# A change to a kernel

A Trainium2 kernel in raw Bass. Each change is traced through the code before it is run; then its result is given, and at the end why.

## The inputs

From the reference program:

~~~python
D_MODEL = 1024
BATCH = 1
SEQ = 512
DEPTH = 1
GRID_W = 64
PLE_DIM = 256
ATT_HEADS = 8
ATT_KV_HEADS = 2
HEAD_DIM = 128
Q_BLOCK = 128
ROPE_THETA = 10000.0
DN_HEADS = 8
DN_DK = 128
DN_DV = 128
CONV_K = 5
CHUNK = 64
EPS = 1e-6
ATT_W = ATT_HEADS * HEAD_DIM
KV_W = ATT_KV_HEADS * HEAD_DIM
DN_KW = DN_HEADS * DN_DK
DN_VW = DN_HEADS * DN_DV
IN_SIZES = (ATT_W, KV_W, KV_W, ATT_W,
            DN_KW, DN_KW, DN_VW, 2 * DN_HEADS, 2 * DN_HEADS, DN_VW,
            D_MODEL, D_MODEL)
IN_W = ATT_W + 2 * KV_W + ATT_W + 2 * DN_KW + DN_VW + 4 * DN_HEADS + DN_VW + 2 * D_MODEL
CTX_LEN = 256
GLA_HEADS = 4
GLA_DK = 64
GLA_DV = 128
GLA_WIDTH = GLA_HEADS * GLA_DV
GATE_RANK = 16
GATE_NORMALIZER = 16.0
POOL_WINDOWS = (2, 4, 8, 16)
POOL_GROUP = 128
POOL_WIDTH = POOL_GROUP * len(POOL_WINDOWS)
MIX_WIDTH = GLA_WIDTH + POOL_WIDTH
Q_COLS = GLA_HEADS * GLA_DK
K_COLS = GLA_HEADS * GLA_DK
V_COLS = GLA_WIDTH
G_COLS = GLA_WIDTH
A_COLS = 2 * GATE_RANK
OFF_K = Q_COLS
def setup_inputs(seed=0):
    out = dict(first_inputs(seed))
    for name, value in second_inputs(seed + 1).items():
        if name != "x":
            out[name + "_2"] = value
    return out
def setup_inputs(seed=0):
    import zlib
    import numpy as np
    out = dict(_drawn_inputs(seed))
    spreads = {}
    factors = {'q_norm': 7.639,
     'k_norm': 8.0,
     'ple_norm': 3.0,
     'norm1_g_2': 3.633,
     'b_decay_2': 3.991,
     'gla_norm_g_2': 23.201,
     'pool_scale_2': 15.747,
     'dn_norm': 5.037,
     'norm_post': 3.817,
     'norm2_g_2': 8.0}
    for name, (base, spread) in spreads.items():
        noise = np.random.default_rng([zlib.crc32(name.encode()), seed]).standard_normal(out[name].shape)
        drawn = base * np.exp(spread * noise) if base else spread * noise
        out[name] = __import__('jax').numpy.asarray(drawn.astype(out[name].dtype))
    for name, factor in factors.items():
        out[name] = (out[name] * factor).astype(out[name].dtype)
    return out
~~~

## The kernel

This version passes the check below. Parts that the changes do not touch are left out, as marked.

~~~python
import itertools
from contextlib import ExitStack
import numpy as np
import concourse.bass as bass
from concourse import mybir
F32 = mybir.dt.float32
U32 = mybir.dt.uint32
ALU = mybir.AluOpType
ACT = mybir.ActivationFunctionType
AXX = mybir.AxisListType.X
P = 128
SEQ, DM = 512, 1024
NT = SEQ // P
KC = DM // P
# ... lines 15 to 24 left out
H2, DK2, DV2 = 4, 64, 128
# ... lines 26 to 37 left out
WC = 256
CK = 64
NCK = SEQ // CK
C_ID, C_ONE, C_EPS = 0, 128, 256
C_SEL = C_EPS + 4
# ... lines 43 to 176 left out
        self.i, self.per, self.at = None, {}, None
# ... lines 178 to 182 left out
    def did(self, ins, sem=None, also=()):
        sem = self.chain if sem is None else sem
        ins.then_inc(sem, 1)
        self.raised[sem] = self.raised.get(sem, 0) + 1
        self.eng.wait_ge(sem, self.value(self.raised, sem))
        for s in also:
            self.raise_(s)
# ... lines 190 to 196 left out
    def need(self, sem, n=1):
        self.followed[sem] = self.followed.get(sem, 0) + n
        self.eng.wait_ge(sem, self.value(self.followed, sem))
# ... lines 200 to 208 left out
        self.at = (dict(self.raised), dict(self.followed))
# ... lines 210 to 212 left out
        for table, before in ((self.raised, self.at[0]), (self.followed, self.at[1])):
# ... lines 214 to 218 left out
def build(nc, a, out, dumps):
    ctx = ExitStack()
    with ctx:
        def sb(name, *shape):
            return ctx.enter_context(nc.sbuf_tensor(name, [P, *shape], F32))
        def sem(name):
            return ctx.enter_context(nc.semaphore(name))
        const = sb("const", C_N)
        ident = const[:, C_ID:C_ID + P]
# ... lines 228 to 238 left out
        fold = const[:, C_SEL:C_SEL + 32]
# ... lines 240 to 246 left out
        ss = small[:, 0:64]
# ... lines 248 to 263 left out
        top = [0]
        def at(off, *shape):
            n = int(np.prod(shape))
            assert off + n <= ARENA, (off, n)
            top[0] = off + n
            v = arena[:, off:off + n]
            if len(shape) == 1:
                return v
            names = "abcde"[:len(shape)]
            return v.rearrange(f"p ({' '.join(names)}) -> p {' '.join(names)}",
                               **{k: s for k, s in zip(names[1:], shape[1:])})
        K = 256
# ... lines 276 to 293 left out
        top[0] = B + 76 * K
# ... lines 295 to 325 left out
        top[0] = D + 16 * K
# ... lines 327 to 367 left out
        ctxt = at(B + 56 * K, NTC, DM)
        rowv = at(B + 80 * K, DM)
        rowv2 = at(top[0], DM)
        tmpB = at(top[0], 2, SEQ)
        junk = at(top[0], DM)
        xn = at(B + 16 * K, NT, DM)
# ... lines 374 to 376 left out
        g2T = at(B + 8 * K, H2, SEQ)
        catT = at(B + 16 * K, KC, SEQ)
# ... lines 379 to 385 left out
        la_at = top[0] = top[0] + DM
        la = at(top[0], NT + NTC, 512)
        G = top[0]
        pm = at(G, 2, NT, SEQ)
        pmT = at(top[0], 2, SEQ)
        top[0] = G + 2048
        kst_at = top[0]
        kst = at(top[0], NT + NTC, 512)
        sq4 = at(top[0], H2, SEQ)
        top[0] -= H2 * SEQ
# ... lines 396 to 403 left out
        scm01, scm23 = at(G, 4, SEQ), at(B + 66 * K, 4, SEQ)
        scm = [scm01[:, n] for n in range(4)] + [scm23[:, n] for n in range(4)]
# ... lines 406 to 410 left out
        zab = at(24 * K, 4, 512)
        rr = zab[:, 0]
        zabs = [zab[:, n] for n in range(4)] + [at(B + 16 * K, 2, 512)[:, n] for n in range(2)]
        x3 = x1
        x3n = at(B, NT, DM)
        h3T = h2T
        rowf = at(B + 16 * K, DM)
        rowg = at(B + 20 * K, DM)
        xg = at(B + 24 * K, 2, DM)
# ... lines 420 to 434 left out
        assert top[0] <= 24 * K
        lshift = at(ARENA - NG - NE, NG + NE)
        xe = at(24 * K, 2, KC, P)
        yb = at(0, 2, DM)
# ... lines 439 to 442 left out
        wout01 = at(top[0], 2, 2, DM)
# ... lines 444 to 446 left out
        ewt = at(top[0], NT, 2)
        slot_f = at(top[0], NT, 2)
        tmax = at(top[0], 16)
        turns_u = at(top[0], 2).bitcast(U32)
        index = at(top[0], ROUNDS * NP + 4).bitcast(U32)
        y_index = at(top[0], ROUNDS * NP).bitcast(U32)
# ... lines 453 to 459 stand in the diff
        win = [win01[:, 0], win01[:, 1], wslot01[:, :, :].rearrange("p a (c n) -> p (a c) n", n=2 * DE),
               at(Y, KC, 2 * DE), at(B, KC, 2 * DE), at(B + 32 * K, KC, 2 * DE)]
        top[0] = Y + KC * 2 * DE
        wout = [wout01[:, 0], wout01[:, 1], at(top[0], 2, DM), at(top[0], 2, DM)]
        assert top[0] <= after_ygat
        top[0] = after_ygat
# ... lines 466 to 468 left out
        wout += [at(top[0], 2, DM), at(16 * K, 2, DM)]
        dummy = const[:, 0:DM]
        wout_early = {(0, 0): gtrow[:, :], (0, 1): const[:, C_HEAD:C_HEAD + DM]}
# ... lines 472 to 484 left out
        def end_banks(t):
            return (psv, psv, pss, pss)[t][:, 2 * (t % 2):2 * (t % 2) + 2, :]
        def scratch(name, *shape):
            return nc.dram_tensor(name, list(shape), F32, kind="Internal").ap()
        xn_dram = scratch("xn_dram", SEQ + 1, DM)
        mix_dram = scratch("mix_dram", P * KC * SEQ)
        y_dram = scratch("y_dram", 2 * SEQ + 1, DM)
        x3_dram = scratch("x3_dram", SEQ, DM)
        gs_dram = scratch("gs_dram", 2, DM)
        psv = ctx.enter_context(nc.psum_tensor("psv", [P, 4, 512], F32))
        pss = ctx.enter_context(nc.psum_tensor("pss", [P, 4, 512], F32))
        names = """chain_v chain_s chain_p phase full_v free_v full_s free_s ld_const ld_vecs ld_rope
# ... lines 497 to 502 left out
            sprev_ready sc_ready o2_ready sq2_ready rt2_ready cat_ready x3_raw x3_ready h3_ready lg_ready
            lexp_ready ld_out half_win win_used wout_used ld_gs yb_ready hidT_ready sil_ready hid_ready out_ready picked_ready icol_ready rows_saved first_ready
# ... lines 505 to 531 left out
        slot_of, before, turn_of, last = [], [], [], {}
# ... lines 533 to 543 left out
        at_key = {key: n for n, (key, _, _, _) in enumerate(weights)}
        def slot_view(n):
            _, _, kc, m = weights[n]
# ... lines 547 to 555 left out
        assert FREED == 4 * HALF
# ... lines 557 to 580 left out
                steps.append(("ada_rows", i))
            if i in (5, 19):
                steps.append(("ada_turn", i))
        S_ATT = 2 + 1 + 8 + 4 + 8
        V_TURN = 9 + NT + 1 + 2
        score_job = {}
        for what, i in steps:
# ... lines 588 to 594 stand in the diff
        SEVEN = [("qkv", 0), ("qkv", 2), ("qkv", 4),
                 ("ga", 0), ("ga", 2), ("bra", 0), ("bra", 2),
                 ("dz", 0), ("dz", 2), ("gd", 0), ("gd", 2), ("brd", 0), ("brd", 2),
                 ("wo", 0), ("wo", 2), ("pleg", 0), ("pleg", 2),
                 ("kv2", 0), ("vp2", 0), ("g2", 0), ("qp2", 0)]
        V_ATT = V_TURN + NH * NT
        SEVEN_JOB = [2, 5, 8, V_ATT, V_ATT + 3, V_ATT + 6, V_ATT + 9, V_ON, V_ON + 3, V_ON + 14, V_ON + 17, V_ON + 20, V_ON + 23,
# ... lines 602 to 628 left out
        def chunk(q, x):
            c = NCK - 1 - q if x else q
            return slice(c * CK, (c + 1) * CK)
        HX = [slice(0, CK), slice(CK, P)]
        def off_block(g, x):
            lower = x == g
            i, j = (32, 0) if lower else (0, 32)
            return slice(x * CK + i, x * CK + i + 32), slice(x * CK + j, x * CK + j + 32), j, i
# ... lines 637 to 642 left out
        def spread(v, n=P):
            return v.unsqueeze(2).broadcast_to([P, v.shape[1], n])
        def over(v, m):
            return v.unsqueeze(1).broadcast_to([P, m, v.shape[1]])
        def by4(v):
            return v.rearrange("p (h n) -> p h n", h=4)
        S_NORM = 219
# ... lines 650 to 657 left out
        def state_at(d, m2, n):
            if n < 4:
                return swork[:, n % 2, d, m2, :]
# ... lines 661 to 663 left out
            return sprev[:, d, m2, 2 * t + u, :]
        def scale_rows(eng, L, V, g):
            for x in range(2):
                o = inv_N[HX[x], g, :, :]
                b = inv_b[HX[x], g, :]
                rows_ = b.unsqueeze(2).broadcast_to([CK, 32, 32]) if x == g else b.unsqueeze(1).broadcast_to([CK, 32, 32])
# ... lines 670 to 674 left out
        def eliminate(L, V, g, j):
            m, w = 31 - j, j + 1
            t = inv_p[g][:, 0:m * w].rearrange("p (i c) -> p i c", c=w)
            L.did(V.tensor_tensor(t, inv_N[:, g, j + 1:32, j:j + 1].broadcast_to([P, m, w]),
                                  inv_X[:, g, j:j + 1, 0:w].broadcast_to([P, m, w]), ALU.mult))
# ... lines 680 to 689 left out
        def _(pe):
            L = Lane(pe, None)
            jobs = {"v": 0, "s": 0}
# ... lines 693 to 695 left out
            def bank(r):
                n = jobs[r]
                if n >= 4:
                    pe.wait_ge(s["free_" + r], n - 3)
                jobs[r] += 1
                return banks[r][:, n % 4, :]
# ... lines 702 to 780 left out
            def turn_chunks(v):
# ... lines 782 to 785 left out
                m.then_inc(s["full_s"], 1)
# ... lines 787 to 790 left out
            def ada_rows():
# ... lines 792 to 797 left out
                m.then_inc(s["full_s"], 1)
                used("s", ("ada", ada[0]), ("ada", ada[0] + 1))
                ada[0] += 2
            def ada_turn():
# ... lines 802 to 806 left out
                m.then_inc(s["full_s"], 1)
# ... lines 808 to 815 left out
            m.then_inc(s["full_s"], 1)
# ... lines 817 to 820 left out
            m.then_inc(s["full_s"], 1)
# ... lines 822 to 835 left out
            strips(bank("s"), w, hT, SEQ).then_inc(s["full_s"], 1)
# ... lines 837 to 866 left out
            for what, i in steps:
                h, t = divmod(i, NT)
                if what == "scores":
                    mm(bank("s"), qkT[:, h, t * P:(t + 1) * P], qkT[:, NH + h // (NH // NKV), :], start=True,
                       stop=True).then_inc(s["full_s"], 1)
# ... lines 872 to 878 left out
                elif what == "head":
                    L.need(s["pT_ready"], NT)
                    kv = 1280 + (i // (NH // NKV)) * HD
                    product(bank("s"), [(atok[:, k, kv:kv + HD], pT[:, i % 2, k, :]) for k in range(NT)])\
                        .then_inc(s["full_s"], 1)
# ... lines 884 to 909 left out
            def off_first(n):
# ... lines 911 to 914 left out
                for h in range(NH):
                    for x in range(2):
                        ib, jb, jc, _ = off_block(g, x)
                        m = mm(o[jb, h * 32:(h + 1) * 32], dC[ib, h, jc:jc + 32], TTb[ib, g, q * 8 + h, :], start=True,
                               stop=True)
                m.then_inc(s["full_s"], 1)
            def off_second(n):
# ... lines 922 to 924 left out
                for h in range(NH):
                    for x in range(2):
                        _, jb, _, _ = off_block(g, x)
                        m = mm(o[jb, h * 32:(h + 1) * 32], T32[jb, g, q * 8 + h, :], dZ[jb, h, :], start=True, stop=True)
                m.then_inc(s["full_s"], 1)
# ... lines 930 to 937 left out
            def new_values(n, hg):
# ... lines 939 to 948 left out
                m.then_inc(s["full_s"], 1)
# ... lines 950 to 968 left out
            for j in range(24 + 2):
# ... lines 970 to 988 left out
                if 0 <= i < 16:
# ... lines 990 to 994 left out
                    m.then_inc(s["full_s"], 1)
# ... lines 996 to 1002 left out
                if j in KK_AT:
                    pe.wait_ge(s["silu_ready"], NH)
                    for q in KK_AT[j]:
# ... lines 1006 to 1010 left out
                        m.then_inc(s["full_s"], 1)
# ... lines 1012 to 1112 left out
            for g in range(4 + 1):
# ... lines 1114 to 1119 left out
                if g >= 1:
                    L.need(s["mT_ready"])
                    o = bank("s")
                    mm(o, wpool[:, g - 1, :], pmT[:, (g - 1) % 2, :], start=True, stop=True)\
                        .then_inc(s["full_s"], 1)
# ... lines 1125 to 1127 left out
            for d in range(2):
                for m2 in range(2):
                    col = d * 256 + m2 * P
# ... lines 1131 to 1133 left out
                    m.then_inc(s["full_s"], 1)
# ... lines 1135 to 1137 left out
                    m.then_inc(s["full_s"], 1)
            for t in range(NT + NTC):
# ... lines 1140 to 1143 left out
                m.then_inc(s["full_s"], 1)
            def gate_row(c0):
                o = bank("s")
                for c in range(4):
                    m = mm(o[:, c * P:(c + 1) * P], mod[:, 16 + c0 + c, 0:1].broadcast_to([P, P]), ident,
                           start=True, stop=True)
                m.then_inc(s["full_s"], 1)
            L.need(s["kst_ready"], NT + NTC)
            L.need(s["k2_ready"])
            for n in range(12):
                if n in (3, 5):
                    gate_row(0 if n == 3 else 4)
                if n == 9:
                    pe.wait_ge(s["ld_wrt"], 32)
                    o = bank("s")
                    product(o[:, 0:NG + NE], [(mod[:, 24 + c, 0:1].broadcast_to([P, P]), wrt[:, c, :])
                                              for c in range(KC)]).then_inc(s["full_s"], 1)
                for d in range(2):
                    t, u = chunk_at(d, n)
                    o = bank("v")
                    tok = slice(u * CH2, (u + 1) * CH2)
                    for m2 in range(2):
                        for hh in range(2):
                            h = 2 * m2 + hh
                            m = mm(o[HX[hh], m2 * P:(m2 + 1) * P], kst[tok, t, d * 256 + h * 64:d * 256 + (h + 1) * 64],
                                   v2[tok, t, h * P:(h + 1) * P], start=True, stop=True)
                    m.then_inc(s["full_v"], 1)
                if n % 2 == 0 and n < 2 * H2:
                    m2, d = divmod(n // 2, 2)
# ... lines 1173 to 1175 left out
                    for t in range(NT):
                        tk = slice(t * P, (t + 1) * P)
                        m = [mm(o[hh][:, tk], kb[HX[hh], d, m2, tk], qb[HX[hh], d, m2, tk], start=True, stop=True)
# ... lines 1179 to 1181 left out
            L.need(s["sc_ready"], 2 * H2)
            L.need(s["sprev_ready"])
            for m2 in range(2):
                o = [bank("s"), bank("s")]
                for d in range(2):
                    for hh in range(2):
                        h = 2 * m2 + hh
                        for t in range(NT):
                            tk = slice(t * P, (t + 1) * P)
                            mm(o[hh][:, tk], v2[:, t, h * P:(h + 1) * P], scm[2 * h + d][:, tk],
                               start=(d == 0 and t == 0), stop=False, skip_group_check=True)
                    for c in range(8):
                        ck = slice(c * CH2, (c + 1) * CH2)
                        m = [mm(o[hh][:, ck], sprev[HX[hh], d, m2, c, :], qb[HX[hh], d, m2, ck], start=False,
                                stop=(d == 1 and c == 7), skip_group_check=True) for hh in range(2)]
                for hh in range(2):
                    m[hh].then_inc(s["full_s"], 1)
            products_by["attention", 0] = jobs["s"]
            wo2 = [slot(("wo2", 0)), slot(("wo2", 1))] + wo23
# ... lines 1201 to 1204 left out
                for c in range(KC):
                    if c == KC // 2:
                        L.need(s["half_ready"])
                    m = mm(o[:, 0:NG + NE], h3T[:, c, t * P:(t + 1) * P], wrt[:, c, :], start=(c == 0),
                           stop=(c == KC - 1))
                m.then_inc(s["full_v"], 1)
# ... lines 1211 to 1242 stand in the diff
                if t == NT - 1:
                    used("v", ("wo2", 0), ("wo2", 1))
                turn_x3(t - 1)
                for b in range(2, 4):
                    token_tile("v", wo2[b], t, catT)
                if t == NT - 1:
# ... lines 1249 to 1268 left out
            for c0 in (0, 4):
                o = bank("s")
                for c in range(4):
                    m = mm(o[:, c * P:(c + 1) * P], mod[:, 40 + c0 + c, 0:1].broadcast_to([P, P]), ident,
                           start=True, stop=True)
                m.then_inc(s["full_s"], 1)
# ... lines 1275 to 1282 left out
            m.then_inc(s["full_s"], 1)
            def turn_xg(o, k, h):
                for c in range(4):
                    m = tr(o[:, c * P:(c + 1) * P], xg[:, k, h * 4 + c::KC], ident)
                m.then_inc(s["full_v"], 1)
            def first_half(o, k, w, freed, second_half_ready, before):
# ... lines 1289 to 1298 left out
                m.then_inc(s["full_s"], 1)
            def turn_hid(o, k, before):
                for c in range(2):
                    m = tr(o[:, c * P:(c + 1) * P], hid[:, k, c::2], ident)
                    if before and c == 0:
                        m.then_inc(s[before], 1)
                m.then_inc(s["full_s"], 1)
            def second_half(banks_, k, n, before):
                for c0, o in zip((0, 512), banks_):
                    for c in range(2):
                        for x in range(2):
                            m = mm(o[x * CAP:(x + 1) * CAP, :], hidT[:, k, c, x * CAP:(x + 1) * CAP],
                                   wout_home(n, x, c)[:, c0:c0 + 512], start=(c == 0), stop=(c == 1))
                            if before and c0 == c == x == 0:
                                m.then_inc(s[before], 1)
                    m.then_inc(s["full_v"], 1)
            assert jobs["s"] % 4 == S_MOE, jobs["s"]
            v0, s0 = jobs["v"], jobs["s"]
            rounds = rounds_of(pe)
            with pe.Fori(0, rounds) as r:
# ... lines 1319 to 1324 left out
                def sbank():
                    n = s0 + round_s[0]
                    round_s[0] += 1
                    pe.wait_ge(s["free_s"], r * (2 * NP) + (n - 3))
                    return pss[:, n % 4, :]
                def turn_pair(n):
                    k = n % 2
                    pe.wait_ge(s[f"xg_k{k}"], r * (HALF * 16) + 16 * (n // 2 + 1))
                    for h in range(2):
                        turn_xg(vbank(), k, h)
                def first(n, before, between=lambda: None):
# ... lines 1336 to 1400 left out
        def _(sp):
            issued = [0]
            def load(dst, src, name):
                sp.dma_start(dst, src).then_inc(s[name], 16)
            def stream_to(key):
                while True:
                    n = issued[0]
                    k, src, _, _ = weights[n]
# ... lines 1409 to 1415 left out
            def load_win(n, x, part=0, parts=1):
                k = n % RING
                c = slice(part * KC // parts, (part + 1) * KC // parts)
                sp.dma_start(win[2 * k + x][:, c, :], win_src[n, x][:, c, :]).then_inc(s["ld_win", k], 16)
            def load_win_halves(n):
                k = n % RING
                for h, signal in ((0, s["half_win"]), (1, s["ld_win", k])):
                    c = slice(h * KC // 2, (h + 1) * KC // 2)
                    for x in range(2):
                        sp.dma_start(win[2 * k + x][:, c, :], win_src[n, x][:, c, :]).then_inc(signal, 16)
            def load_wout(n, x):
                k = n % RING
                sp.dma_start(wout[2 * k + x], wout_src[n, x]).then_inc(s["ld_wout", k], 16)
            def load_wout_early(x, c):
                sp.dma_start(wout_early[x, c], wout_src[RING, x][:, c, :]).then_inc(s["ld_pm", 0], 16)
            def save(t):
                sp.wait_ge(s["x3_ready"], t + 1)
                sp.dma_start(xn_dram[t * P:(t + 1) * P, :], x3n[:, t, :]).then_inc(s["ld_tile", t], 16)
                sp.dma_start(x3_dram[t * P:(t + 1) * P, :], x3[:, t, :]).then_inc(s["ld_tile", t], 16)
            def third_pair(t):
                sp.wait_ge(s["ld_tile", t], 48)
                sp.wait_ge(s["half_ready"], 2 * NT + NTC + t + 1)
                for x in range(2):
                    load_win(2, x, t, NT)
# ... lines 1440 to 1443 left out
            load(const[:, C_HEAD:], a["c_masks"][:, C_HEAD:], "ld_const")
            load(rope, a["c_rope"], "ld_rope")
            load(qkn[:, 0, :], a["q_norm"].partition_broadcast(P), "ld_rope")
            load(qkn[:, 1, :], a["k_norm"].partition_broadcast(P), "ld_rope")
            load(gpar[:, 0, :], a["a_log"].rearrange("a d h -> a (d h)").partition_broadcast(P), "ld_res")
            load(gpar[:, 1, :], a["dt_bias"].rearrange("a d h -> a (d h)").partition_broadcast(P), "ld_res")
            stream_to(("qkv", 3))
            sp.wait_ge(s["zeroed"], 2)
            load(y_dram[0:2 * SEQ, :].rearrange("(p r) (h n) -> p (r h) n", p=P, h=2),
                 arow.rearrange("p a n -> p (a n)").unsqueeze(1).broadcast_to([P, 16, 2 * WC]), "rows_saved")
# ... lines 1454 to 1456 left out
            for t in range(NTC):
                load(ctxt[:, t, :], a["ctx_2"][0, t * P:(t + 1) * P, :], "ld_ctx")
            load(mixT.rearrange("p c n -> p (c n)"), mix_dram.rearrange("(p n) -> p n", p=P), "mix_kept")
            load(rowv, a["norm_post"].partition_broadcast(P), "ld_res")
            load(rowv2, a["ple_norm"].partition_broadcast(P), "ld_res")
            stream_to(("gd", 3))
            load(pinT, a["p_t"], "ld_p")
            stream_to(("brd", 3))
            for t in range(NT):
                load(x1[:, t, :], a["x"][0, t * P:(t + 1) * P, :], "ld_res")
            load(wa2, a["w_a2"].rearrange("p (c n) -> p c n", n=32), "ld_p")
            stream_to(("vp2", 1))
            await_stage(sp, 4)
            load(bdec, a["b_decay_2"].rearrange("a d k -> a (d k)").partition_broadcast(P), "ld_small")
# ... lines 1471 to 1474 left out
            load(wpool, a["w_pool_2"][0].rearrange("g c d -> c g d"), "ld_small")
# ... lines 1476 to 1478 left out
            for q in range(4):
                for d in range(2):
                    load(wdec[32 * q + RANK * d:32 * q + RANK * (d + 1), d * 256:(d + 1) * 256],
# ... lines 1482 to 1486 left out
            stream_to(("wo2", 1))
            sp.wait_ge(s["ld_gs"], 32)
            load(gsp[:, :, :], gs_dram.rearrange("a (p c) -> p a c", p=P), "ld_gs")
            load(wrt[:, :, 0:4], a["w_router_group_2"][0].rearrange("(c p) n -> p c n", p=P), "ld_wrt")
            load(wrt[:, :, 4:36], a["w_router_expert_2"][0].rearrange("(c p) n -> p c n", p=P), "ld_wrt")
            sp.wait_ge(s["kst_ready"], NT + NTC)
            load(wo23[0], wo23_src[0], "ld_small")
            sp.wait_ge(s["sprev_ready"], 1)
            load(wo23[1], wo23_src[1], "ld_small")
            sp.wait_ge(s["full_s"], products_by["attention", 0])
# ... lines 1497 to 1502 stand in the diff
            r, many = products_by["block", len(weights) - 1]
# ... lines 1504 to 1519 stand in the diff
            for x, c in wout_early:
                load_wout_early(x, c)
            load(rowf, a["final_norm_g_2"].rearrange("(a n) -> a n", a=1).partition_broadcast(P), "ld_rowf")
            sp.wait_ge(s["lexp_ready"], 4)
            sp.wait_ge(s["turns_ready"], 2)
            load_wout(2, 1)
            rounds = rounds_of(sp)
            with sp.Fori(0, rounds) as r:
                def next_win(n):
                    for part in range(pieces[n]):
# ... lines 1530 to 1532 left out
                        else:
                            for x in range(2):
                                load_win(n, x, part, pieces[n])
                def next_wout(n, used):
                    sp.wait_ge(s["wout_used"], r * NP + used)
                    for x in range(2):
                        if n != RING or (x, 0) not in wout_early:
                            load_wout(n, x)
# ... lines 1541 to 1549 left out
                with sp.If(r + 1 < rounds):
                    for x, c in wout_early:
                        load_wout_early(x, c)
                    for k in range(RING):
                        used = max(n for n in range(NP) if n % RING == k) + 1
                        sp.wait_ge(s["win_used"], r * FREED + freed_by[used - 1])
                        for part in range(pieces[k]):
                            for x in range(2):
                                load_win(k, x, part, pieces[k])
# ... lines 1559 to 1562 left out
            def x3_again(t):
                sp.dma_start(x3[:, t, :], x3_dram[t * P:(t + 1) * P, :]).then_inc(s["ld_tile", t], 16)
# ... lines 1565 to 1568 left out
            for t in READ:
                if t in READ[2:]:
                    x3_again(t)
                for k in range(2):
                    sp.dma_start(ygat[:, k, t, :], y_dram[k * SEQ + t * P:k * SEQ + (t + 1) * P, :])\
                        .then_inc(s["ld_tile", t], 16)
            for n, t in enumerate(END):
                sp.wait_ge(s["out_ready"], n + 1)
                sp.dma_start(out[0, t * P:(t + 1) * P, :], x3[:, t, :]).then_inc(s["ld_out"], 16)
# ... lines 1578 to 1581 left out
        def _(act):
            L = Lane(act, s["chain_s"])
            seen = [0]
            A = nc.scalar.activation
            def full():
                L.need(s["full_s"])
                seen[0] += 1
                return pss[:, (seen[0] - 1) % 4, :]
            def evict(dst, n, sig, func=ACT.Copy, **kw):
# ... lines 1591 to 1594 left out
                L.did(A(dst, src, func, **kw), s[sig] if sig else None, [s["free_s"]])
# ... lines 1596 to 1599 left out
            def ada_rows():
                b = full()
                if not ada[0]:
                    act.wait_ge(s["rows_saved"], 16)
                L.did(A(arow[:, ada[0] % 2, :], b[:, 0:WC], ACT.Copy), s["row_ready"], [s["free_s"]])
# ... lines 1605 to 1740 left out
            def off_first(n):
                g, _ = step_of(n)
                b = full()
                for x in range(2):
                    _, jb, _, _ = off_block(g, x)
                    L.did(A(dZ[jb, :, :], b[jb, 0:256].rearrange("p (h n) -> p h n", h=NH), ACT.Copy),
                          s["z_ready"] if x else None, [s["free_s"]] if x else [])
            def off_second(n):
                g, _ = step_of(n)
                act.wait_ge(s["tte_ready"], n + 1)
                b = full()
                for x in range(2):
                    _, jb, _, ic = off_block(g, x)
# ... lines 1754 to 1853 left out
            L.did(A(junk, mo[:, 0, :], ACT.Square, accum_out=ss[:, 0:1]), s["sums_ready"])
            root(ss[:, 0:NT])
            for t in range(NT):
                for c0 in (0, 512):
                    evict(et[:, t, c0:c0 + 512], 512, None)
            for t in range(NT):
                b = full()
                L.did(A(x1T[:, 4:8, t * P:(t + 1) * P], by4(b), ACT.Copy), None, [s["half_ready"], s["free_s"]])
# ... lines 1862 to 1872 left out
            def gated_squares(t):
                L.did(A(mo[:, t, :], et[:, t, :], ACT.Square, accum_out=ss[:, t:t + 1]), s["sums_ready"])
# ... lines 1875 to 1883 left out
            for t in range(NT):
                act.wait_ge(s["x1_ready"], NT + t + 1)
                L.did(A(sg[:, NT - 1, :], x1[:, t, :], ACT.Square, accum_out=ss[:, 32 + t:33 + t]))
                if t < 2:
                    context_value(t)
            L.did(A(ss[:, 32:32 + NT], ss[:, 32:32 + NT], ACT.Sqrt, bias=eps, scale=1.0 / DM), s["rs_out"])
# ... lines 1890 to 1895 left out
            corner_of(17, None, ACT.Copy, corner_c)
# ... lines 1897 to 1901 left out
            corner_of(18, None, ACT.Copy, corner_c)
# ... lines 1903 to 1908 left out
            corner_of(20, None, ACT.Copy, corner_c)
            for j in range(2):
                evict(q2T[:, j, :], SEQ, "k2_ready", ACT.Copy, scale=DK2 ** -0.5)
# ... lines 1912 to 1917 left out
            for g in range(4):
                b = full()
                L.did(A(catT[:, 4 + g, :], b, ACT.Copy, scale=cols[:, V_PS + g:V_PS + g + 1]), s["cat_ready"], [s["free_s"]])
            phase(5)
            for n in range(4):
                d, m2 = divmod(n, 2)
# ... lines 1924 to 1929 left out
                L.did(A(dec2[:, d, m2, 0:8], ends, ACT.Exp, scale=1.0 / GATE_NORM), s["bexp_ready"], [s["free_s"]])
                b = full()
                ends = b[:, 0:CTX].rearrange("p (c i) -> p c i", i=CH2)[:, :, CH2 - 1 if d == 0 else 0]
                L.did(A(dec2[:, d, m2, 8:12], ends, ACT.Exp, scale=1.0 / GATE_NORM), s["bexp_ready"], [s["free_s"]])
            for t in range(NT + NTC):
                evict(kst[:, t, :], 512, "kexp_ready", ACT.Exp, scale=1.0 / GATE_NORM)
            L.did(A(ss[:, 60:61], eps, ACT.Sqrt))
            for c0 in (0, 512):
# ... lines 1938 to 1950 stand in the diff
                    turned(h3T, t - 1, gain[:, 16:24], None)
                if t == NT - 1:
                    turned(h3T, t, gain[:, 16:24], None)
                root(ss[:, t:t + 1])
            L.need(s["lg_ready"])
            L.did(A(lexp, lexp, ACT.Exp), s["lexp_ready"])
            for c0 in (0, 512):
                evict(rowg[:, c0:c0 + 512], 512, "lexp_ready")
            b = full()
            L.did(A(row_f[:, NP:], b[:, NP:ROUNDS * NP], ACT.Copy), s["lexp_ready"], [s["free_s"]])
            q0 = seen[0]
            def silu_of(k, job):
                L.need(s["full_s"])
                L.need(s["sil_used"])
                L.did(A(sil[:, k, :], pss[:, (q0 + job) % 4, 0:DE], ACT.Silu), None, [s["sil_ready"]])
            def hid_turned(k, job):
                L.need(s["full_s"])
                L.did(A(hidT[:, k, :, :], pss[:, (q0 + job) % 4, 0:2 * P].rearrange("p (c n) -> p c n", c=2),
                        ACT.Copy), None, [s["hidT_ready"], s["free_s"]])
            raised = {s["sil_ready"]: NP, s["hidT_ready"]: NP, s["free_s"]: NP, s["chain_s"]: 2 * NP, s["mask_kept"]: 1}
            followed = {s["full_s"]: 2 * NP, s["sil_used"]: NP, s["mask_turned"]: 1}
            rounds = rounds_of(act)
            with act.Fori(0, rounds) as r:
# ... lines 1974 to 1982 left out
                L.did(A(mask_t.rearrange("p t n -> p (t n)"), pss[:, q0 % 4, :], ACT.Copy), s["mask_kept"])
# ... lines 1984 to 1988 left out
            def root_of(n):
# ... lines 1990 to 1993 left out
                else:
                    act.wait_ge(s["x3_ready"], NT + n + 1 - sum(u in FOLDED for u in END[:n]))
                    x = x3[:, t, :]
                L.did(A(ygat[:, 0, t, :], x, ACT.Square, accum_out=ss[:, t:t + 1]), s["sq_ready"])
                L.did(A(ss[:, t:t + 1], ss[:, t:t + 1], ACT.Sqrt, bias=eps, scale=1.0 / DM), s["rs_out"])
            root_of(0)
            for t in FOLDED:
                act.wait_ge(s["ld_tile", t], 96)
                for k in range(2):
                    ins = A(ygat[:, k, t, :], ygat[:, k, t, :], ACT.Copy, scale=ewt[:, t, k:k + 1])
# ... lines 2004 to 2007 left out
        def _(pool):
# ... lines 2009 to 2019 left out
            def diagonal(n):
# ... lines 2021 to 2024 left out
                src = TT32[:, g, q * 8:(q + 1) * 8, :].unsqueeze(2).broadcast_to([P, NH, 2, 32])
                m = diag32.rearrange("p (a n) -> p a n", a=2).unsqueeze(1).broadcast_to([P, NH, 2, 32])
# ... lines 2027 to 2086 left out
            pool.wait_ge(s["full_s"], score_job[6 * NT - 1] + 1)
# ... lines 2088 to 2173 left out
            def gather(k, rows_):
                nc.gpsimd.indirect_dma_start(
                    xg[:, k, :], None, xn_dram, bass.IndirectOffsetOnAxis(rows_, 0),
                    bounds_check=SEQ, oob_is_err=False).then_inc(s[f"xg_k{k}"], 16)
# ... lines 2178 to 2190 left out
            pool.wait_ge(s["rows_saved"], 16 * 2)
# ... lines 2192 to 2230 left out
            for k in range(2):
                pool.wait_ge(s[f"xg_k{k}"], last * 16 + 32)
                pool.wait_ge(s[f"st_y{k}"], last * 16 + (32 - 16 * k))
        @block.vector
        def _(dve):
            L = Lane(dve, s["chain_v"])
            seen = [0]
            V = nc.vector
            def full():
                L.need(s["full_v"])
                seen[0] += 1
                return psv[:, (seen[0] - 1) % 4, :]
# ... lines 2243 to 2245 left out
            def squares(v, dst, j):
                L.did(V.tensor_tensor_reduce(j, v, v, 1.0, 0.0, ALU.mult, ALU.add, dst))
# ... lines 2248 to 2251 left out
            def mul(o, x, y, *sig):
                L.did(V.tensor_tensor(o, x, y, ALU.mult), *sig)
# ... lines 2254 to 2360 left out
            for i in range(NH * NT + 1):
                if i < NH * NT:
                    dve.wait_ge(s["full_s"], score_job[i] + 1)
# ... lines 2364 to 2681 left out
            for t in (0, 1):
                gated_embedding(t, 1)
                squares(et[:, t, :], ss[:, t:t + 1], junk)
# ... lines 2685 to 2687 left out
            L.did(V.reciprocal(ss[:, 32:32 + NT], ss[:, 32:32 + NT]))
# ... lines 2689 to 2700 left out
            for c0, n in ((0, SEQ), (SEQ, CTX)):
                b = full()
                L.did(V.tensor_copy(a2T[:, c0:c0 + n], b[:, 0:n]), s["a2_ready"], [s["free_v"]])
# ... lines 2704 to 2715 left out
            for g in range(4):
                b = full()
                if g >= 2:
                    dve.wait_ge(s["cat_ready"], g - 1)
# ... lines 2720 to 2726 left out
            for n in range(4):
                d, m2 = divmod(n, 2)
                L.need(s["bexp_ready"], 2)
                mul(qb[:, d, m2, :], q2T[:, m2, :], eb[:, n % 2, :])
                mul(kb[:, d, m2, :], k2T[:, m2, :], enb[:, n % 2, :], s["qb_ready"])
            for t in range(NT + NTC):
                L.need(s["kexp_ready"])
                kv = kst[:, t, :].rearrange("p (d n) -> p d n", d=2)
                mul(kv, kv, k2[:, t, :].unsqueeze(1).broadcast_to([P, 2, 256]), s["kst_ready"])
            L.did(V.memset(swork[:, 0, :, :, :], 0.0))
            for n in range(12):
                for d in range(2):
# ... lines 2739 to 2743 left out
                    ins = [V.scalar_tensor_tensor(state_at(d, m2, n + 1), state_at(d, m2, n), dec2[:, d, m2, c:c + 1],
                                                  b[:, m2 * P:(m2 + 1) * P], ALU.mult, ALU.add) for m2 in range(2)]
# ... lines 2746 to 2750 left out
                if n % 2 == 0 and n < 2 * H2:
                    m2, d = divmod(n // 2, 2)
                    for hh in range(2):
                        b = full()
                        mul(by4(scm[2 * (2 * m2 + hh) + d]), by4(b), over(blk[d], 4), s["sc_ready"], [s["free_v"]])
            L.raise_(s["sprev_ready"])
            for h in range(H2):
                L.need(s["rt2_ready"])
# ... lines 2759 to 2768 stand in the diff
                turned(h3T, t, gain[:, 16:24], None, "h3_ready")
            def logits(t):
                b = full()
# ... lines 2772 to 2778 stand in the diff
                    if t and b2 == 2:
                        turned_x3(t - 1)
                    cs = slice(b2 * WC, (b2 + 1) * WC)
                    b = full()
                    mul(tmp, b[:, 0:WC], gtrow[:, cs], s["free_v"])
                    add(x1[:, t, cs], x1[:, t, cs], tmp, s["x3_raw"] if b2 == 3 else None)
                if t == NT - 1:
# ... lines 2786 to 2788 left out
                if t < NT - 1:
                    norm(t)
                    scale(x3n[:, t, :], x3[:, t, :], ss[:, t:t + 1], s["x3_ready"])
            turned_x3(NT - 1)
            norm(NT - 1)
            scale(x3n[:, NT - 1, :], x3[:, NT - 1, :], ss[:, NT - 1:NT], s["x3_ready"])
            iota = const[:, C_IOTA:C_IOTA + NE]
            rev = const[:, C_REV:C_REV + EPG]
            L.did(V.tensor_copy(ycol, spare.broadcast_to([P, 2])), s["index_ready"])
            scale(rthr, iota[:, 1:ROUNDS], float(CAP))
            logits(NT - 1)
            def along(v, m):
                return v.unsqueeze(2).broadcast_to([P, v.shape[1], m])
            def first_largest(hot, at_, v, most, tmp):
# ... lines 2803 to 2805 left out
                mul(tmp, tmp, over(rev[:, 0:n], NT))
                L.did(V.tensor_reduce(at_, tmp, AXX, ALU.max))
                L.did(V.tensor_tensor(hot, tmp, along(at_, n), ALU.is_ge))
            gmax, gat, e1, e2, at1, at2, den, _ = [rcol[:, k, :] for k in range(8)]
            ghot = rgrp[:, 1]
            first_largest(ghot, gat, lg[:, :, 0:NG], gmax, rgrp[:, 0])
            ghot_e = ghot.unsqueeze(3).broadcast_to([P, NT, NG, EPG])
            by_group = rexp.rearrange("p t (g e) -> p t g e", g=NG)
            mul(by_group, lg[:, :, 4:36].rearrange("p t (g e) -> p t g e", g=NG), ghot_e)
# ... lines 2815 to 2819 left out
            L.did(V.tensor_tensor(lexp[:, :, NG], e2, e1, ALU.subtract), s["lg_ready"])
            for k in range(2):
                o = pick[:, :, k, :].rearrange("p t (g e) -> p t g e", g=NG)
                mul(o, ghot_e, rhot[:, k].unsqueeze(2).broadcast_to([P, NT, NG, EPG]))
# ... lines 2824 to 2828 left out
            mul(rtok, pick, const[:, C_TOK:C_TOK + 2 * NT].rearrange("p (t k) -> p t k", k=2).unsqueeze(3)
                .broadcast_to([P, NT, 2, NE]))
# ... lines 2831 to 2834 left out
            L.did(V.reciprocal(ewt[:, :, 0], den))
            mul(ewt[:, :, 1], ewt[:, :, 0], e)
            b = full()
            place = b[:, 0:NT * NE].rearrange("p (t n) -> p t n", t=NT).unsqueeze(2).broadcast_to([P, NT, 2, NE])
            mul(rplace, pick, place)
# ... lines 2840 to 2849 left out
            first_round = slice(0, NP)
# ... lines 2851 to 2960 left out
~~~

## The check

Each version is built for the chip and then run in the instruction-level simulator with its race detector on. The run must end, and the outputs must be finite and agree with the reference within bounds. A version can fail by a data race, a semaphore race, a deadlock, NaN or inf, wrong values, a read of memory that it has not written, or a refusal by the build. The simulator fills memory that was never written with NaN and refuses most reads of bytes that still belong to an earlier tile.

## Change 1, to the kernel above

~~~diff
--- before.py
+++ after.py
@@ -453,7 +453,7 @@
         icol = at(top[0], 2).bitcast(U32)
         ycol = at(top[0], 2).bitcast(U32)
         zero = arow[:, 0, 0:P]
-        ygat = at(top[0], 2, NT, DM)
+        ygat = at(131 * K, 2, NT, DM)
         Y = top[0] - 2 * NT * DM
         after_ygat = top[0]
         tok_at = at(0, NT, 2, ROUNDS, NE)
@@ -588,7 +588,7 @@
             if what == "scores":
                 score_job[i] = S_ATT + len(score_job) + sum(w in ("head", "ada_rows", "ada_turn", "gate")
                                                             for w, _ in steps[:steps.index((what, i))])
-        S_MOE = 2
+        S_MOE = 3
         KK_AT = {8: (0, 1), 9: (2, 3)}
         V_CONV = V_TURN + NH * NT + 12
         V_ON = V_CONV + 24 + 3 + (NCK - 1) * 10 + 2
@@ -1211,32 +1211,43 @@
             def turn_x3(t):
                 L.need(s["x3_raw"])
                 turn_features(x3[:, t, :])
+            first = [bank("v") for _ in range(4)]
+            def pooled_part(b):
+                for c in range(4, KC):
+                    mm(first[b][:, 0:WC], catT[:, c, 0:P], wo2[b][:, c, :], start=(c == 4), stop=False)
+            def spread_first():
+                L.need(s["o2_ready"])
+                assert jobs["s"] == S_NORM, jobs["s"]
+                o = bank("s")
+                for h in range(H2):
+                    m = mm(o[:, h * P:(h + 1) * P], ident[:, 32 * h:32 * h + 1].broadcast_to([P, P]), rr[:, 0:P],
+                           start=True, stop=True)
+                m.then_inc(s["full_s"], 1)
+            def spread_others():
+                L.need(s["o2_ready"])
+                for h in range(H2):
+                    hq = slice(h * 32, (h + 1) * 32)
+                    mm(bank("s")[:, 0:SEQ - P], fold[hq, 0:1].broadcast_to([32, P]), rr[hq, P:SEQ], start=True, stop=True)\
+                        .then_inc(s["full_s"], 1)
+            L.need(s["cat_ready"], 4)
+            for b in range(2):
+                pooled_part(b)
             L.need(s["sq2_ready"], H2)
             o = bank("s")
             for h in range(H2):
                 m = mm(o[h * 32:(h + 1) * 32, :], ones[:, 0:32], sq4[:, h, :], start=True, stop=True)
             m.then_inc(s["full_s"], 1)
-            first = [bank("v") for _ in range(4)]
+            pooled_part(2)
+            spread_first()
+            pooled_part(3)
+            L.need(s["cat_ready"])
             for b in range(4):
-                for c in range(4, KC):
-                    mm(first[b][:, 0:WC], catT[:, c, 0:P], wo2[b][:, c, :], start=(c == 4), stop=False)
-                if b == 1:
-                    L.need(s["o2_ready"])
-                    assert jobs["s"] == S_NORM, jobs["s"]
-                    for h in range(H2):
-                        hq = slice(h * 32, (h + 1) * 32)
-                        mm(bank("s"), fold[hq, 0:1].broadcast_to([32, P]), rr[hq, :], start=True, stop=True)\
-                            .then_inc(s["full_s"], 1)
-            L.need(s["cat_ready"], 4)
-            for c in range(2):
-                L.need(s["cat_ready"])
-                for b in range(4):
-                    mm(first[b][:, 0:WC], catT[:, c, 0:P], wo2[b][:, c, :], start=False, stop=False)
-            L.need(s["cat_ready"], 2)
-            for b in range(4):
-                for c in range(2, 4):
+                for c in range(4):
                     m = mm(first[b][:, 0:WC], catT[:, c, 0:P], wo2[b][:, c, :], start=False, stop=(c == 3))
                 m.then_inc(s["full_v"], 1)
+                if b == 1:
+                    spread_others()
+            L.need(s["cat_ready"], H2)
             for t in range(1, NT):
                 for b in range(2):
                     token_tile("v", wo2[b], t, catT)
@@ -1497,6 +1508,9 @@
             for x in range(2):
                 load_win(0, x)
             load_wout(2, 0)
+            sp.wait_ge(s["full_s"], S_NORM)
+            for x in range(2):
+                load_wout(1, x)
             for t in range(NT - 1):
                 save(t)
                 third_pair(t)
@@ -1504,16 +1518,11 @@
             sp.wait_ge(s["full_" + r], many)
             load_win(1, 0)
             await_stage(sp, 6)
+            load_win(1, 1)
             for x in range(2):
                 load_wout(0, x)
+            load(xn_dram[SEQ:, :].rearrange("o (p n) -> (o p) n", p=KC), zero[0:KC, :], "rows_saved")
             save(NT - 1)
-            load(xn_dram[SEQ:, :].rearrange("o (p n) -> (o p) n", p=KC), zero[0:KC, :], "rows_saved")
-            load_win(1, 1)
-            for x in range(2):
-                load_wout(1, x)
-            sp.wait_ge(s["lg_ready"], 1)
-            for k in range(2):
-                sp.wait_ge(s[f"xg_k{k}"], 16)
             third_pair(NT - 1)
             for k in range(2):
                 sp.wait_ge(s[f"st_y{k}"], 16)
@@ -1938,13 +1947,15 @@
                 evict(gtrow[:, c0:c0 + 512], 512, None)
             evict(lshift, NG + NE, None)
             L.need(s["qb_ready"], 4)
-            for h in range(H2):
-                b = full()
-                L.did(A(sq4[:, h, :], b, ACT.Square), s["sq2_ready"])
-                L.did(A(catT[:, h, :], b, ACT.Copy), s["rt2_ready"], [s["free_s"]])
+            for m2 in range(2):
+                both = [(2 * m2 + n, full()) for n in range(2)]
+                for h, b in both:
+                    L.did(A(sq4[:, h, :], b, ACT.Square), s["sq2_ready"])
+                for h, b in both:
+                    L.did(A(catT[:, h, :], b, ACT.Copy), s["rt2_ready"], [s["free_s"]])
             evict(rr, SEQ, "rt2_ready", ACT.Sqrt, bias=eps, scale=1.0 / DV2)
-            L.need(s["full_s"], H2)
-            seen[0] += H2
+            L.need(s["full_s"], H2 + 1)
+            seen[0] += H2 + 1
             act.sem_inc(s["phase"])
             for t in range(NT):
                 if t:
@@ -2759,10 +2770,18 @@
                 o = catT[:, h, :]
                 L.did(V.scalar_tensor_tensor(o, o, cols[:, V_GLA:V_GLA + 1], g2T[:, h, :], ALU.mult, ALU.mult))
             L.need(s["rt2_ready"])
-            L.did(V.reciprocal(rr, rr), s["o2_ready"])
+            def roots_of(c0, c1):
+                L.did(V.reciprocal(rr[:, c0:c1], rr[:, c0:c1]), s["o2_ready"])
+            roots_of(0, P)
+            dve.wait_ge(s["full_s"], S_NORM + 1)
+            dve.wait_ge(s["free_s"], S_NORM)
+            o = catT[:, 0:H2, 0:P]
+            mul(o, o, by4(pss[:, S_NORM % 4, :]), s["cat_ready"], [s["free_s"]])
+            roots_of(P, SEQ)
             for h in range(H2):
-                dve.wait_ge(s["full_s"], S_NORM + H2)
-                mul(catT[:, h, :], catT[:, h, :], pss[:, (S_NORM + h) % 4, :], s["cat_ready"], [s["free_s"]])
+                dve.wait_ge(s["full_s"], S_NORM + 1 + h + 1)
+                o = catT[:, h, P:SEQ]
+                mul(o, o, pss[:, (S_NORM + 1 + h) % 4, 0:SEQ - P], s["cat_ready"], [s["free_s"]])
             L.did(V.memset(zero, 0.0))
             tmp = scm01[:, 0, 0:WC]
             def turned_x3(t):
@@ -2772,7 +2791,7 @@
                 L.did(V.scalar_tensor_tensor(lg[:, t, :], b[:, 0:NG + NE], ss[:, t:t + 1], lshift, ALU.mult, ALU.add),
                       s["free_v"])
             def norm(t):
-                squares(x3[:, t, :], ss[:, t:t + 1], scm01[:, 2:4, :].rearrange("p a n -> p (a n)"))
+                squares(x3[:, t, :], ss[:, t:t + 1], zab[:, 2:4].rearrange("p a n -> p (a n)"))
                 inv_root(ss[:, t:t + 1], DM)
             for t in range(NT):
                 for b2 in range(4):
~~~

### Trace

1. Hunks in order.
 - `ygat` is placed at `131 * K` instead of `top[0]`; `Y`, `after_ygat`, `win[3]`, `wout[2]`, `wout[3]` and what follows move.
 - `S_MOE` goes from 2 to 3.
 - PE: pooled products start before the square sum; the spread is split into one job for tile 0 and four jobs for columns 128 to 511 (`cat_ready`, `o2_ready`, `full_s`, banks of `pss` and `psv`).
 - SP: `load_wout(1, x)` moves up behind `full_s >= S_NORM`.
 - SP: `load_win(1, 1)` and the zero row of `xn_dram` move before `save(NT - 1)`; the waits on `lg_ready` and `xg_k` go.
 - ACT: squares of a pair come before its copies; `seen` skips 5.
 - DVE: reciprocal and scaling are split by columns; a `free_s` wait is added.
 - DVE: scratch of `norm` becomes `zab[:, 2:4]`.

2. Addresses. `K` is 256 words. `ygat` is 2*4*1024 = 8192 words, so 131K to 163K, and `Y` = 131K. `win[3]` takes 4096 words if `DE` is 256: 131K to 147K. `wout[2]` is 147K to 155K and `wout[3]` 155K to 163K, which ends exactly at `after_ygat`, so the assert holds. The total against `ARENA` cannot be formed.

3. `G` is not printed. From `G`: `scm01` is G to G+8K, `kst` G+8K to G+20K, `sq4` G+20K to G+28K. If G is 131K, `scm01[:, 2:4]` lies inside `win[3]` and `sq4` lies across `wout[2]` and `wout[3]`. This matches the two edits: the scratch leaves `scm01[:, 2:4]`. It is an inference, not a proof.

4. Does the early `load_wout(1, x)` hit `sq4` while PE reads it? The attention jobs are 214 to 217 and the square sum is 218, because `assert jobs["s"] == S_NORM` holds with 219 straight after it. `full_s >= 219` is met by the square sum's own increment on its last matmul. The Trainium skill's TensorE page says matmuls complete in program order, so every reader of `sq4`, `scm`, `sprev` and `qb` is finished. Closed for those buffers.

5. `s` jobs. Tile 0's spread is job 219, bank 3; the others are 220 to 223, banks 0, 1, 2, 3. Job 219 needs `free_s >= 216`; 222 needs 219, which ACT's `rr` evict supplies; 223 needs 220, which is DVE's raise after the first scaling. PE reaches 223 only after `L.need(s["cat_ready"])` for the fifth increment, and DVE's raise of `free_s` follows that instruction without depending on PE. No cycle.

6. DVE reads `pss[:, S_NORM % 4, :]` = bank 3 after `full_s >= 220`, then `(S_NORM + 1 + h) % 4` after 221 + h. At h=0 that is job 220, bank 0; at h=3, `full_s >= 224`, bank 3. The counts agree. ACT's `L.need(s["full_s"], H2 + 1)` and `seen[0] += H2 + 1` skip the same five. One extra job takes the remainder from 2 to 3, matching `S_MOE`.

7. Can DVE's raise of `free_s` mix with ACT's? `dve.wait_ge(s["free_s"], S_NORM)` makes all 219 earlier frees precede it. ACT's next free concerns a job after 223, reached after `x3_raw`, which DVE raises after all its scaling. Closed.

8. `cat_ready`: ACT gives 4, DVE gives 1 and then 4, total 9. PE needs 4, then 5, then 9. DVE's increments come after `rt2_ready`, which ACT raises after its own four. `o2_ready` is raised twice by `roots_of` and needed twice. Closed.

9. Order of the new chain: PE square sum, ACT `rr`, DVE `roots_of(0, P)`, PE `spread_first`, DVE scaling, PE products b=0 and b=1, PE `spread_others` after the second `roots_of`, DVE four scalings. `first` now takes its four `v` banks earlier; the frees they need come before `sprev_ready`. ACT frees each pair without needing the next. No wait points backwards.

10. Values. `spread_first` has `ident[:, 32 * h:32 * h + 1]` as stationary operand, so each output row is `rr[32h, 0:128]`. All 128 rows of `rr` are written by the square sum's four quadrants. Four 128-column pieces fill one bank with `start=True`; the PSUM page says `first_mm` clears bits and not data, and no piece accumulates. `by4` and `catT[:, 0:H2, 0:P]` are both [128, 4, 128], with one PSUM input. The later jobs use 384 columns and four different banks for the four row tiles. Each `first[b]` starts at c=4 in its own bank and ends at c=3. Legal and equal in value.

11. Overlap inside buffers: PE reads `rr[:, 0:P]` while DVE may write `rr[:, P:SEQ]`, and reads `catT[:, c, 0:P]` while DVE writes columns from 128 on. The bytes are disjoint.

12. ACT pair order: two `full()` calls take two different banks, both read twice, and the free follows the copy. `sq2_ready` reaches 4 and `rt2_ready` 5 as before.

13. `norm` scratch: `zab[:, 2:4]` is 28K to 32K, inside `xe = at(24 * K, 2, KC, P)`. A `win` or `wout` slot cannot share it, since `xe` is live with them in the round loop. `xe` is first filled after the gather, hence after `norm`. `rr` is only 24K to 26K. Closed on that layout.

14. Zero row: the load reads `zero`, written by `V.memset(zero, 0.0)`. `save(NT - 2)` has already waited `x3_ready >= 3`, raised by DVE after that memset completed under `did`. `rows_saved` still goes 16, then 32. Closed.

15. `load_win(1, 1)` formerly followed `x3_ready >= 4`. Now it follows `many`, `await_stage(sp, 6)` and `third_pair(2)`. `used("v", ("wo2", 0), ("wo2", 1))` stands before the tiles b=2, 3 of t=3, so `many` alone may not cover `wo23`. Whether `wo23` lies in 131K to 147K, and whether stage 6 includes PE's work after those tiles, stands in left-out lines. DVE's late `tmp` is at G, inside `win[3]` on the layout of step 3. Open, without a shown overlap.

16. Removed waits: `turn_pair` keeps its own wait on `xg_k`, and `third_pair` its own on `ld_tile` and `half_ready`. `wout_early` writes `gtrow`, covered by `x3_ready >= 4`, and `const[:, C_HEAD:...]`. DVE still reads `C_TOK`, `C_IOTA` and `C_REV` for routing, and the old `xg_k` wait came after most of those reads. Their offsets relative to `C_HEAD` are left out, as is what raises `st_y` to 16. Those waits stood before `third_pair`, not beside `load_wout_early`, which suits traffic ordering better than protection. Open.

17. Weighing: the counts, banks and operands all close, and the address edits fit each other. The riskiest new access is `load_win(1, 1)` into 131K to 147K, closed only as far as `sp.wait_ge(s["full_" + r], many)` and `await_stage(sp, 6)` reach; next is `wout_early` over `const`. If either fails it is a data race. A pass is the likelier forecast.

Verdict before the run: it passes the check (chance of passing: 64 in 100).

### Result

The version passed the check. It also gave the right result on a Trainium2 chip.

## Why change 1 passed

A near version failed with a semaphore race:

~~~text
SemaphoreRace: DVE (I-12556) increments semaphore 107:free_s from 220 to 221 and is not ordered after PE (I-4900)'s wait for it >= 220, which can be met by Activation (I-8848) (incremented it to 219) and also by this update: on hardware the wait may pass after either.
~~~

From that version to this one:

~~~diff
--- before.py
+++ after.py
@@ -2775,4 +2775,5 @@
             roots_of(0, P)
             dve.wait_ge(s["full_s"], S_NORM + 1)
+            dve.wait_ge(s["free_s"], S_NORM)
             o = catT[:, 0:H2, 0:P]
             mul(o, o, by4(pss[:, S_NORM % 4, :]), s["cat_ready"], [s["free_s"]])
~~~

The delicate place is `free_s` at the handover from ACT to DVE. ACT frees job 218 in `evict(rr, SEQ, "rt2_ready", ...)`. By `did`, the activation raises `rt2_ready`, ACT waits for it, and only then raises `free_s` to 219. DVE needs only `rt2_ready` for `roots_of(0, P)`. Job 219 needs `free_s >= 216`, so `dve.wait_ge(s["full_s"], S_NORM + 1)` does not show that ACT's raise has happened.

Without the added wait, nothing orders ACT's increment against DVE's, so they can fill the count in either order. PE's wait for 220 is job 223's bank wait, `n - 3`. It should mean that DVE freed job 219. The message names this: 220 can be met by Activation's increment (to 219) or by DVE's 220 to 221 update.

`dve.wait_ge(s["free_s"], S_NORM)` puts all 219 earlier frees before DVE's first raise, so 220 comes from the tile-0 scaling alone. The older kernel waited for `full_s >= S_NORM + H2`, which is 223; job 222 needed `free_s >= 219`, and this ordered ACT first. For a `>=` wait like PE's here, which is not already known to be met and where every raise is 1, the rule is that an increment which the wait does not count must be ordered after that wait or after the increments it counts.

The simulator and the chip both accept this version; the near version has no chip run shown.

The trace in hindsight. Step 11 is wrong on timing for `rr`: DVE writes `rr[:, P:SEQ]` only after `full_s >= S_NORM + 1`, when PE's reads of `rr[:, 0:P]` are over, so the two never overlap; its conclusion holds. Step 7 decided it: it asked whether DVE's raises could mix with ACT's and closed that with the `free_s` wait; step 5's counts (222 needs 219, 223 needs 220) agree with the message. It left out why `rt2_ready` alone is too early. Step 3 was an inference from an unprinted `G`; steps 15 and 16 stayed open on left-out lines. The run reports no race for the early `load_win(1, 1)` or for the removed waits, which settles those doubts for the simulator's check only.

To carry over. When a change splits one wait so that a second engine starts raising a shared count earlier, check that the first engine's last raise, which `did` issues after the data signal, is ordered before it, or that each raise a wait does not count comes after that wait or after the raises it counts, because a data signal or a full count may not cover that raise.
